# A change to a kernel

A Trainium2 kernel in raw Bass. Each change is traced through the code before it is run; then its result is given, and at the end why.

## The inputs

From the reference program:

~~~python
D_MODEL = 1024
BATCH = 1
SEQ = 512
DEPTH = 1
CTX_LEN = 256
GRID_W = 64
N_HEADS = 16
N_KV_HEADS = 4
GROUP = N_HEADS // N_KV_HEADS
HEAD_DIM = D_MODEL // N_HEADS
ATTN_WIDTH = N_HEADS * HEAD_DIM
KV_WIDTH = N_KV_HEADS * HEAD_DIM
WINDOW = 128
Q_BLOCK = 128
ROPE_BASE = 10000.0
CONV_WIDTH = D_MODEL
CONV_SIZE = 3
N_EXPERTS = 16
EXPERT_FF = D_MODEL
CAPACITY_FACTOR = 2
N_MOD = 6
IN_WIDTH = ATTN_WIDTH + 2 * KV_WIDTH + 3 * CONV_WIDTH + 2 * D_MODEL
EPS = 1e-6
NEG_INF = -1e30
GMLP_WIDTH = 768
GMLP_GROUPS = 4
GMLP_GROUP_DIM = GMLP_WIDTH // GMLP_GROUPS
GMLP_CHUNK = 128
HEAD_DIM_2 = 64
HEADS_PER_GROUP = 4
DILATED_GROUPS = ((128, 1), (512, 4), (2048, 16))
N_ATTN_GROUPS = 3
N_ATTN_HEADS = N_ATTN_GROUPS * HEADS_PER_GROUP
ATTN_WIDTH_2 = N_ATTN_HEADS * HEAD_DIM_2
ATTN_OUT_WIDTH = HEADS_PER_GROUP * HEAD_DIM_2
ATTN_BLOCK = 128
ROPE_THETA = 500000.0
ROT_DIM = HEAD_DIM_2 // 4
N_BRANCHES = 2
D_FF = 2816
CONV_WIDTH_2 = 3
_drawn_inputs = setup_inputs
def setup_inputs(seed=0):
    out = dict(first_inputs(seed))
    for name, value in second_inputs(seed + 1).items():
        if name != "x":
            out[name + "_2"] = value
    return out
def setup_inputs(seed=0):
    import zlib
    import numpy as np
    out = dict(_drawn_inputs(seed))
    spreads = {}
    factors = {'ctx': 3.696,
     'norm1_g': 5.212,
     'attn_sink': 8.0,
     'norm2_g': 6.415,
     'mix_norm_g_2': 4.801,
     'gmlp_norm_g_2': 8.0,
     'ffn_norm_g_2': 11.121,
     'conv_b_2': 31.946,
     'final_norm_g_2': 8.07}
    for name, (base, spread) in spreads.items():
        noise = np.random.default_rng([zlib.crc32(name.encode()), seed]).standard_normal(out[name].shape)
        drawn = base * np.exp(spread * noise) if base else spread * noise
        out[name] = jnp.asarray(drawn.astype(out[name].dtype))
    for name, factor in factors.items():
        out[name] = (out[name] * factor).astype(out[name].dtype)
    return out
~~~

## The kernel

This version passes the check below. Parts that the changes do not touch are left out, as marked.

~~~python
from contextlib import ExitStack
import numpy as np
import concourse.bass as bass
from concourse import mybir
P = 128
T = 512
D = 1024
L = 256
NE = 16
CAP = 64
FF = 2816
F32 = mybir.dt.float32
# ... lines 13 to 17 left out
AX = mybir.AxisListType
TWO_PI_INV = 0.15915494309189535
MAGIC = 12582912.0
C_COS, C_SIN, C_IOTA, C_FREQ, C_SIGN, C_ID = 0, 512, 1024, 1088, 1089, 1090
# ... lines 22 to 26 left out
def two_pi_parts():
    parts, rest = [], 2.0 * np.pi
# ... lines 29 to 34 left out
class Queues:
# ... lines 36 to 44 left out
    def wait(self, e, tokens):
        for t in tokens:
# ... lines 47 to 55 left out
            self.items[e].append(lambda sem=sem, value=value, e=e: self.eng[e].wait_ge(sem, value))
    def op(self, e, fn, *tokens, inc=True):
        self.wait(e, tokens)
        if inc:
            self.count[e] += 1
            sem = self.sem[e]
            self.items[e].append(lambda: fn(self.eng[e]).then_inc(sem, 1))
            return (e, sem, self.count[e])
        self.items[e].append(lambda: fn(self.eng[e]))
        return None
    def new_sem(self, name):
        return [name, self.ctx.enter_context(self.nc.semaphore(name)), 0]
    def dma(self, e, out, in_, s, *tokens):
        self.wait(e, tokens)
        s[2] += 16
        value, sem = s[2], s[1]
        self.items[e].append(lambda: self.eng[e].dma_start(out, in_).then_inc(sem, 16))
        return (s[0], sem, value)
    def load(self, out, in_, token):
        self.items["sp"].append(lambda: self.eng["sp"].dma_start(out, in_).then_inc(token[1], 16))
# ... lines 76 to 78 left out
def build(nc, a, out):
    with ExitStack() as top:
        q = Queues(nc, top)
        sc = ExitStack()
        def sb(name, cols, dt=F32, stack=top, parts=P):
            return stack.enter_context(nc.sbuf_tensor(name, [parts, cols], dt))
        ps = top.enter_context(nc.psum_tensor("ps", [P, 8 * 512], F32))
        def bank(b, lo=0, hi=512):
            return ps[:, b * 512 + lo:b * 512 + hi]
        free = {b: None for b in range(8)}
        def mm(o, l, r, start, stop, *tokens, inc=False):
            return q.op("pe", lambda e: e.matmul(o, l, r, start=start, stop=stop, skip_group_check=True),
                        *tokens, inc=inc)
        def tr(o, i, ident, *tokens, inc=False):
            return q.op("pe", lambda e: e.transpose(o, i, ident), *tokens, inc=inc)
        def act(o, i, f, *tokens, bias=None, scale=None, accum=None):
            kw = {}
            if bias is not None:
                kw["bias"] = bias
            if scale is not None:
                kw["scale"] = scale
            if accum is not None:
                kw["accum_out"] = accum
            return q.op("act", lambda e: e.activation(o, i, f, **kw), *tokens)
        def tt(o, x, y, op, *tokens, e="dve"):
            return q.op(e, lambda g: g.tensor_tensor(o, x, y, op), *tokens)
        def ts(o, x, s1, s2, op0, op1, *tokens, e="dve"):
            return q.op(e, lambda g: g.tensor_scalar(o, x, s1, s2, op0, op1), *tokens)
        def ts1(o, x, s1, op0, *tokens, e="dve"):
            return q.op(e, lambda g: g.tensor_scalar(o, x, s1, None, op0), *tokens)
        def stt(o, x, s, y, op0, op1, *tokens):
            return q.op("dve", lambda g: g.scalar_tensor_tensor(o, x, s, y, op0, op1), *tokens)
# ... lines 111 to 162 left out
        soon = []
# ... lines 164 to 170 left out
        lb = {"banks": [0, 1], "n": 0}
# ... lines 172 to 181 left out
        def lin_t(*args):
            for _ in lin_steps(*args):
                pass
        def lin_wide(s, hh, hl, N, evac, *tokens):
            ahead(s)
            nm = s.cols // P
# ... lines 188 to 202 left out
        def lin_steps(parts, hh, hl, N, evac, *tokens):
            nm = parts[0].cols // P
            tot = sum(s.nk for s in parts)
            bs = [None] * nm
            if len(parts) > 1:
                bs = [next_bank() for _ in range(nm)]
            base = 0
            for n, s in enumerate(parts):
                ahead(s)
                hi, lo, tok, i = s.split
                for m in range(nm):
                    if bs[m] is None:
                        bs[m] = next_bank()
                    o = bank(bs[m], 0, N)
                    for k in range(s.nk):
                        first, last = base + k == 0, base + k == tot - 1
                        c = slice(m * P, (m + 1) * P)
                        w = (free[bs[m]], tok) if k == 0 else ()
                        g = [t[base + k] if isinstance(t, dict) else t for t in tokens]
                        mm(o, hi[:, k, c], hh[:, base + k, 0:N], first, False, *w, *g)
                        mm(o, hi[:, k, c], hl[:, base + k, 0:N], False, False)
                        t = mm(o, lo[:, k, c], hh[:, base + k, 0:N], False, last,
                               inc=last or (k == s.nk - 1 and m == nm - 1))
                    if m == nm - 1:
                        wfree[i] = t
                    flush()
                    if last:
                        free[bs[m]] = evac(m, o, t)
                    yield
                base += s.nk
        def lin_units(s, hh, hl, N, evac, *tokens):
            prepare(s)
            hi, lo, tok, i = s.split
            for m in range(s.cols // P):
                b = next_bank()
                o = bank(b, 0, N)
                c = slice(m * P, (m + 1) * P)
                for k in range(s.nk):
                    g = [t[k] if isinstance(t, dict) else t for t in tokens]
                    mm(o, hi[:, k, c], hh[:, k, 0:N], k == 0, False, free[b], tok, *g)
                    mm(o, hi[:, k, c], hl[:, k, 0:N], False, False)
                    t = mm(o, lo[:, k, c], hh[:, k, 0:N], False, k == s.nk - 1, inc=k == s.nk - 1)
                    if k == s.nk - 1:
                        wfree[i] = t
                        free[b] = evac(m, o, t)
                        flush()
                    if k % 2:
                        advance()
                        if m == 0 and k == 1:
                            n = plan.index(s) + 1
                            if n < len(plan) and slabs.index(plan[n]) <= slabs.index(s) + 3:
                                soon.append(plan[n].steps)
                        yield
# ... lines 256 to 271 left out
        acc2 = sb("acc2", 512)
# ... lines 273 to 286 left out
        small = sb("small", 192)
        tb = sb("tb", 1540)
        state["tb"] = None
        X = sb("X", 4096)
        x_d = nc.dram_tensor("x_spill", (P, 4096), F32, kind="Internal").ap()
        s_sp = q.new_sem("s_sp")
# ... lines 293 to 302 left out
        ident = cst[:, C_ID:C_ID + 128]
        sc1 = ExitStack()
        wsp[:] = [[sb(f"wsp{i}{h}", 2048, F32R, sc1) for h in "hl"] for i in range(2)]
        H = sb("H", 8192, F32R, sc1)
# ... lines 307 to 311 left out
        tbr = sb("tbr", 512, F32R, sc1)
        mk = sb("mk", M_END1, BF16, sc1)
        Hh = H[:, 0:4096].rearrange("p (c t) -> p c t", t=T)
        Hl = H[:, 4096:8192].rearrange("p (c t) -> p c t", t=T)
# ... lines 316 to 345 left out
        free[0] = t_vt1
# ... lines 347 to 353 left out
        def mod_slab(s, n):
# ... lines 355 to 360 left out
            for h in range(2):
                t2 = tr(bank(b, 256 + 2 * h, 258 + 2 * h), mrow[:, h * P:(h + 1) * P], ident[0:2, 0:2], t,
                        inc=h == 1)
# ... lines 364 to 428 left out
        def apply(norm, src, gA, evac, *tokens, dst=None):
            N = norm.N
# ... lines 431 to 438 left out
        def split_to(hh, hl, done, gB=None, after=None):
            def f(c, o, t):
                N = o.shape[-1]
# ... lines 442 to 450 left out
        def sp_slab(w, k0, nk, c0, ncols=256):
# ... lines 452 to 502 left out
        free[5] = t_vt2
# ... lines 504 to 515 left out
        Q = KR[:, 6144:8192].rearrange("p (i t) -> p i t", t=T)
        Vx = V[:, 0:1024].rearrange("p (a n) -> p a n", n=256)
        Vc = V[:, 1024:1536].rearrange("p (a n) -> p a n", n=256)
        def twice(src, hi, lo, m, N, t):
            tr_ = tbr[:, 0:N]
            t0 = act(tr_, src, ACT.Copy, t, state.get("tbr"))
# ... lines 522 to 542 left out
        t_h = {}
        nx.tok = {0: state["tb"], 1: state["tb"]}
        apply(nx, Xv, gA1, split_to(Hh, Hl, t_h, sh1, after=t_ctx_done), t_gA)
# ... lines 546 to 549 left out
        def rope(o, t, cos, sin, mask, after):
# ... lines 551 to 553 left out
            t3 = tt(w, w, sin, ALU.mult, t1, t_cst, e="pool")
            t4 = tt(u, u, w, ALU.add, t2, t3, e="pool")
            return u, t4, t2
        t_kx = []
        def ev_k(m, o, t):
            u, t4, t2 = rope(o, t, cosT, sinT, half_turn, state.get("tb2"))
# ... lines 560 to 576 left out
        def scores(g, b, jj, t_q):
            lo_, hi_ = max(0, b - 1) * P, min(4, b + 2) * P
            W = hi_ - lo_
# ... lines 580 to 583 left out
            t_pn, S_ = [], {}
            for i in range(2):
                idx = 2 * jj + i
                h = 4 * g + idx
                if i:
                    w0, c0 = 4 * 512, 3 * 512 + 256
                else:
                    w0, c0 = 3 * 512 - W, 3 * 512
                S0, S1 = ps[:, w0:w0 + W], ps[:, c0:c0 + 256]
                qa = Q[:, idx, b * P:(b + 1) * P]
# ... lines 594 to 603 left out
            for i in range(2):
                h, S = S_[i]
                mx = sm[:, base + i:base + i + 1]
                t = q.op("dve", lambda e, mx=mx, S=S: e.reduce_max(mx, S, axis=AX.X), t, p_free[pn])
            for i in range(2):
                h, S = S_[i]
                mx, nm = sm[:, base + i:base + i + 1], sm[:, 16 + base + i:17 + base + i]
                su, es = sm[:, 32 + base + i:33 + base + i], sm[:, 48 + base + i:49 + base + i]
# ... lines 612 to 617 left out
        def normalise(job):
            g, b, jj, pn, lo_, nch, t_pn = job
            base, W, pb = 8 * pn, nch * P, pbuf[pn]
            for i in range(2):
                su, es = sm[:, 32 + base + i:33 + base + i], sm[:, 48 + base + i:49 + base + i]
# ... lines 623 to 625 left out
        def turn_p(job):
            g, b, jj, pn, lo_, nch, t_pn = job
# ... lines 628 to 630 left out
            for c0 in range(0, nt, 2):
                bk = 6 + (c0 // 2) % 2
                for c in range(c0, min(nt, c0 + 2)):
                    for i in range(2):
                        p0 = c * P if i == 0 else (c + 2) % nt * P
                        t = tr(bank(bk, (c - c0) * 256 + i * P, (c - c0) * 256 + (i + 1) * P),
                               pb[:, i, p0:p0 + P], ident, t_pn, free[bk],
                               inc=c == min(nt, c0 + 2) - 1 and i == 1)
# ... lines 639 to 645 left out
        def values(job):
            g, b, jj, pn, lo_, nch, t_pn, t_ev = job
            ob = bank(5, 0, P)
# ... lines 649 to 693 left out
        def q_units(g, m):
            def ev_q(_, o, t):
                u, t4, t2 = rope(o, t, cosT, sinT, half_turn, state.get("tb2"))
                def parts():
                    yield
                    t0 = act(tbr[:, :], u, ACT.Copy, t4, state.get("tbr"), scale=0.125)
                    for par in range(2):
                        r = slice(64 * par, 64 * par + 64)
                        i = 2 * m + par
                        t1 = act(Q[0:64, i, :], u[r, :], ACT.Copy, t4, state.get(("scores", m)), scale=0.125)
                    yield
                    for par in range(2):
                        r = slice(64 * par, 64 * par + 64)
                        i = 2 * m + par
                        t3 = stt(Q[64:128, i, :], u[r, :], 0.125, tbr[r, :].bitcast(F32), ALU.mult, ALU.subtract,
                                 t0, state.get(("scores", m)))
                    state["tbr"] = t3
                    state["tb2"] = [t1, t3]
                    t_q[g, m] = [t1, t3]
# ... lines 713 to 729 left out
        for _ in q_units(0, 0):
# ... lines 731 to 733 left out
        fill = fills()
        scored = turned = None
        for g in range(4):
            for n in range(8):
                new = scores(g, n % 4, n // 4, t_q[g, n // 4])
# ... lines 739 to 744 left out
                turned = turn_p(scored) if scored else None
# ... lines 746 to 748 left out
                scored = new
                next(fill, None)
        for _ in fill:
# ... lines 752 to 765 left out
        for c in range(8):
            t1 = act(yh[:, c, :], yf[:, c, :], ACT.Copy, t_y[c], state["scores"])
            t_ys[c] = tt(yl[:, c, :], yf[:, c, :], yh[:, c, :].bitcast(F32), ALU.subtract, t1, state["scores"])
        t_reload = q.dma("act", X[:, :], x_d, s_sp, t_ys[7], t_spill)
        t_conv = t_att
        lb["banks"] = [0, 1, 2, 3, 4, 5, 6]
        sg = tb[:, 0:1024].rearrange("p (m t) -> p m t", t=T)
        Mv = M[:, :].rearrange("p (c t) -> p c t", t=T)
        def gate_pair(sl, hh, hl, toks, put, Hh=Hh, Hl=Hl, hook=None):
            for n in range(len(sl)):
# ... lines 776 to 782 left out
                lin_t([sl[n][0]], Hh, Hl, T, ev_g)
                if hook and n == len(sl) - 1:
                    hook()
                lin_t([sl[n][1]], hh, hl, T, ev_p, toks)
# ... lines 787 to 793 left out
        t_gA2 = stt(gA2[:, :], modv[:, 32:40, 0], 1.0, n2g, ALU.add, ALU.mult, t_mod)
        g1c, sh2, g2c = modv[:, 16:24, 0], modv[:, 24:32, 0], modv[:, 40:48, 0]
        t_o = {}
        for c in range(8):
            t1 = act(yh[:, c, :], oT[:, c, :], ACT.Copy, t_gc, t_oT[c])
            t_o[c] = tt(yl[:, c, :], oT[:, c, :], yh[:, c, :].bitcast(F32), ALU.subtract, t1, t_gc)
        t_mh = {}
        def split_m(c):
            t1 = act(Hh[:, c, :], Mv[:, c, :], ACT.Copy, state["h_done"], t_m[c])
            t_mh[c] = tt(Hl[:, c, :], Mv[:, c, :], Hh[:, c, :].bitcast(F32), ALU.subtract, t1)
        posi = A[:, 2048:2560].bitcast(I32)
        s_pos = q.new_sem("s_pos")
        t_pos = q.dma("act", posi, a["positions_2"].to_broadcast([P, T]), s_pos, t_o[7])
        cos2, sin2 = cst[:, C_COS:C_COS + 512], cst[:, C_SIN:C_SIN + 512]
        ang, tn, nh, nl = (A[:, 512 * i:512 * i + 512] for i in range(4))
        def trig():
            t = cp(ang, posi, t_pos, t_o[7])
            t = ts1(ang, ang, cst[:, C_FREQ:C_FREQ + 1], ALU.mult, t, t_cst)
            yield
            t = ts1(tn, ang, TWO_PI_INV, ALU.mult, t)
            yield
            t = ts1(tn, tn, MAGIC, ALU.add, t)
            yield
            t = ts1(tn, tn, MAGIC, ALU.subtract, t)
            yield
            t = ts(nh, tn, 1.0 / 2048, MAGIC, ALU.mult, ALU.add, t)
            yield
            t = ts(nh, nh, MAGIC, 2048.0, ALU.subtract, ALU.mult, t)
            yield
            t = tt(nl, tn, nh, ALU.subtract, t)
            yield
            for cpart in two_pi_parts():
                for nn in (nh, nl):
                    t = stt(ang, nn, -cpart, ang, ALU.mult, ALU.add, t)
                    yield
            t = ts(ang, ang, float(np.float32(3.1415925)), float(np.float32(-3.1415925)), ALU.min, ALU.max, t)
            yield
# ... lines 831 to 834 left out
            t_sn = ts1(sin2, sin2, cst[:, C_SIGN:C_SIGN + 1], ALU.mult, t_cs)
# ... lines 836 to 838 left out
        def put_second(c, o, s, t, tg):
            t = tt(s, o, s, ALU.mult, t, tg)
            for _ in range(4):
                next(trig_steps, None)
# ... lines 843 to 852 left out
        for _ in trig_steps:
            pass
# ... lines 855 to 868 left out
        rx.append((sb("rx6", 2048, F32, sc2), q.new_sem("slotx6")))
# ... lines 870 to 875 left out
        aft_v = [t_att, state["tb2"], state["tbr"], state["scores"]]
# ... lines 877 to 888 left out
        for pr in range(8):
# ... lines 890 to 892 left out
            for k in range(4):
                for e in (2 * pr, 2 * pr + 1):
                    s_exp.setdefault((e, "d"), []).append(xslab(wd[e], 2 * k))
        s_wr = q.new_sem("s_wr")
        t_wr = q.dma("act", wr[:, :].rearrange("p (k e) -> p k e", e=16),
# ... lines 898 to 901 left out
        for k in range(8):
            t = mm(ps[0:16, 5 * 512:5 * 512 + 1], wrv[:, k, :], sh2[:, k:k + 1], k == 0, k == 7, t_wr, t_mod,
                   free[5], inc=k == 7)
        lbias = small[0:16, 96:97]
        t_lb = free[5] = cp(lbias, ps[0:16, 5 * 512:5 * 512 + 1], t)
# ... lines 907 to 909 left out
        lb["banks"] = [0, 1, 2, 3]
        rt = {}
        def turn_x(c):
            b = 4 + c % 2
            for i in range(4):
                t = tr(bank(b, i * P, (i + 1) * P), Xv[:, c, i * P:(i + 1) * P], ident, t_X[c], free[b], inc=i == 3)
            v = bank(b).rearrange("p (i d) -> p i d", d=P)
            hi, lo = (h[:, :, c * P:(c + 1) * P] for h in htv)
            t0 = act(hi, v, ACT.Copy, t, t_ga)
            rt["ht"] = free[b] = tt(lo, v, hi.bitcast(F32), ALU.subtract, t0, t_ga)
            rt["lg"] = mm(ps[0:16, 6 * 512:7 * 512], wrgv[:, c, :], Xv[:, c, :], c == 0, c == 7, t_wrg,
                          free[6], inc=c == 7)
        for n in range(4):
            def ev_o(m, o, t):
                c = 2 * n + m
                t_X[c] = stt(Xv[:, c, :], o, g1c[:, c:c + 1], Xv[:, c, :], ALU.mult, ALU.add, t, t_reload)
                n2.add(c, Xv[:, c, :], t_X[c])
                late.append(lambda: turn_x(c))
                return t_X[c]
            lin_t([s_wo[n]], Hh, Hl, T, ev_o, t_mh)
        t_p1 = wfree[s_wo[3].split[3]]
        last_p1.append(t_p1)
# ... lines 932 to 937 left out
        t = tt(lgT, ps[0:16, 6 * 512:7 * 512], rs[0:16, :], ALU.mult, rt["lg"], n2.done, last_p1)
        free[6] = t
        t = ts1(lgT, lgT, lbias, ALU.add, t, t_lb)
        b = 4
        for i in range(4):
            t = tr(bank(b, i * 16, i * 16 + 16), lgT[:, i * P:(i + 1) * P], ident[0:16, 0:16], t, free[b], inc=i == 3)
        af3 = af[:, 0:64].rearrange("p (i e) -> p i e", e=16)
        lg = bank(b, 0, 64).rearrange("p (i e) -> p i e", e=16)
        mx4, sm4 = small[:, 64:68], small[:, 68:72]
        t = q.op("dve", lambda e: e.reduce_max(mx4, lg, axis=AX.X), t)
        t = tt(af3, lg, mx4.unsqueeze(2).to_broadcast([P, 4, 16]), ALU.subtract, t, aft_v)
        free[b] = t
        t = act(af[:, 0:64], af[:, 0:64], ACT.Exp, t)
        t = q.op("dve", lambda e: e.reduce_sum(sm4, af3, axis=AX.X), t)
        t = q.op("dve", lambda e: e.reciprocal(sm4, sm4), t)
        t_af = tt(af3, af3, sm4.unsqueeze(2).to_broadcast([P, 4, 16]), ALU.mult, t)
        for i in range(4):
            t = tr(ps[0:16, 6 * 512 + i * P:6 * 512 + (i + 1) * P], af[:, i * 16:(i + 1) * 16], ident, t_af, free[6],
                   inc=i == 3)
        for i in range(4):
            t2 = tr(bank(5, i * P, (i + 1) * P), rs[:, i * P:(i + 1) * P], ident, n2.done, free[5], inc=i == 3)
        t3 = act(rth[:, :], bank(5), ACT.Copy, t2, last_p1)
        wk = [XE[0:16, 2048:2560], XE[0:16, 2560:3072]]
        sel, slo = XE[0:16, 3072:3584], XE[0:16, 3584:4096]
        m8 = small[0:16, 72:80]
        t = cp(wk[0], ps[0:16, 6 * 512:7 * 512], t, last_p1)
        free[6] = t
# ... lines 965 to 968 left out
        t = ts1(sel, wk[0], 0.0, ALU.is_lt, t)
# ... lines 970 to 972 left out
        t_rt = free[5] = tt(rtl[:, :], bank(5), rth[:, :].bitcast(F32), ALU.subtract, t3, aft_v)
        for i in range(4):
            t = tr(bank(6, i * 16, (i + 1) * 16), slo[:, i * P:(i + 1) * P], ident[0:16, 0:16], t_slo, free[6],
                   inc=i == 3)
        t_slt = cp(slt[:, :], bank(6, 0, 64), t, aft_v)
        free[6] = t_slt
# ... lines 979 to 987 left out
        def gather(part4):
# ... lines 989 to 993 left out
            for i in range(4):
                for part in (rth, rtl):
                    t = mm(bank(b, 0, 256), part[:, i * P:(i + 1) * P], Gq[:, i, :], i == 0 and part is rth,
                           i == 3 and part is rtl, t_rt, tg, free[b], inc=i == 3 and part is rtl)
            t_r = free[b] = act(Rs, bank(b, 0, 256), ACT.Copy, t, t_R[0])
            for c in range(8):
                b = next_bank()
                for i in range(4):
                    for part in range(2):
                        t = mm(bank(b, 0, 256), htv[part][:, i, c * P:(c + 1) * P], Gq[:, i, :],
                               i == 0 and part == 0, i == 3 and part == 1, t_ht, tg, free[b],
                               inc=i == 3 and part == 1)
                o = XEb[n][:, c, :]
                free[b] = stt(o, bank(b, 0, 256), gA2[:, c:c + 1], Rs, ALU.mult, ALU.mult, t, t_r,
                              t_e.get(4 * part4 - 5), t_slt)
                t_xe[part4, c] = act(o, o, ACT.Identity, free[b], bias=sh2[:, c:c + 1])
            t_R[0] = [free[b]]
            t_Gf[part4] = t
        lb["banks"] = [0, 1, 2, 3]
# ... lines 1013 to 1015 left out
        def gate_rows(pr):
            g4 = gr[:, :].rearrange("p (i e j) -> p i e j", e=2, j=64)
            t0 = onehot(g4, 2 * pr, 2, gr_st["free"])
            t0 = tt(g4, g4, af3[:, :, 2 * pr:2 * pr + 2].unsqueeze(3).to_broadcast([P, 4, 2, 64]), ALU.mult, t0)
            def pe():
                for i in range(4):
                    t = tr(bank(7, i * P, (i + 1) * P), gr[:, i * P:(i + 1) * P], ident, t0, free[7], inc=i == 3)
# ... lines 1023 to 1034 left out
        def expert(e):
            n = e % 2
            res = {}
            for which, b in (("g", n), ("u", 2 + n)):
                for k in range(8):
                    s = s_exp[e, which][k // 2]
                    for h in range(2):
                        t = mm(bank(b)[64 * h:64 * h + 64, :], XEb[e // 4 % 2][:, k, e % 4 * 64:(e % 4 + 1) * 64],
                               s.raw[:, k % 2, h * 512:(h + 1) * 512], k == 0, k == 7,
                               s.token, free[b], t_xe[e // 4, k], inc=k % 2 == 1 and h == 1)
                    s.released = t
                res[which] = t
            t_e[e] = t
            t1 = act(sil[n], bank(n), ACT.Silu, res["g"], sil_free[n])
            free[n] = t1
            t2 = tt(hsv[n], bank(2 + n), sil[n], ALU.mult, t1, res["u"], hs_free[n])
# ... lines 1051 to 1053 left out
        def turn(e, t2):
            n = e % 2
            for c in range(4):
                t = tr(bank(4, c * P, (c + 1) * P), hsv[n][:, c * P:(c + 1) * P], ident, t2, free[4], inc=c == 3)
# ... lines 1058 to 1061 left out
        def down(pr, toks):
            for k in range(8):
                for dh in range(2):
                    for n in range(2):
                        s = s_exp[2 * pr + n, "d"][k // 2]
                        t = mm(bank(5 + dh)[64 * n:64 * n + 64, :], hTv[n][:, k % 4, k // 4, :],
                               s.raw[:, k % 2, dh * 512:(dh + 1) * 512], k == 0, k == 7,
                               s.token, toks[n], free[5 + dh],
                               inc=(k % 2 == 1 and dh == 1) or k == 7)
# ... lines 1071 to 1075 left out
            t2 = act(Yv[n][:, 512:1024], bank(6), ACT.Copy, t, Y_free[n])
# ... lines 1077 to 1079 left out
        def combine(pr, bs=(7,), hook=None):
            for c in range(8):
                b = bs[c % len(bs)]
                t = mm(bank(b), Yv[pr % 2][:, c * P:(c + 1) * P], GT[:, (pr % 2) * 512:(pr % 2) * 512 + 512], True, True,
                       t_Y[pr], gated[pr], free[b],
                       inc=True)
                free[b] = t_X2[c] = stt(Xv[:, c, :], bank(b), g2c[:, c:c + 1], Xv[:, c, :], ALU.mult, ALU.add, t)
# ... lines 1087 to 1090 left out
        for pr in range(8):
# ... lines 1092 to 1096 left out
            if pr in (1, 2, 4):
                lb["banks"] = [1, 3, 5, 6]
# ... lines 1099 to 1120 left out
        free[0] = t
# ... lines 1122 to 1128 left out
        H = sb("H2", 8192, F32R, sc3)
        Hh = H[:, 0:4096].rearrange("p (c t) -> p c t", t=T)
        Hl = H[:, 4096:8192].rearrange("p (c t) -> p c t", t=T)
# ... lines 1132 to 1134 left out
        def sp3(w, k0, nk, c0, ncols=256):
            s = slab(rows(w, k0, nk, c0, ncols), nk, ncols, pool=slots)
            plan.append(s)
# ... lines 1138 to 1142 left out
        s_qk2, s_g1 = [], []
        for jj in range(2):
            s_qk2.append([[sp3(w_in2, 0, 8, o + 256 * g + 128 * jj, 128) for o in (1536, 2304)] for g in range(3)])
            s_g1 += [sp3(w_in2, 0, 8, 4864 + 256 * n) for n in (2 * jj, 2 * jj + 1)]
# ... lines 1147 to 1150 left out
        for half in range(2):
            o0 = 1408 * half
            ups = []
            for n in range(6):
                w = 256 if n < 5 else 128
                ups.append((sp3(wup, 0, 8, o0 + 256 * n, w), sp3(wup, 0, 8, FF + o0 + 256 * n, w)))
            s_up.append(ups)
            s_dn.append([(sp3(wdn, 11 * half, 6, 256 * n), sp3(wdn, 11 * half + 6, 5, 256 * n)) for n in range(4)])
        lb["banks"] = [0, 1, 2, 3, 4, 5, 6, 7]
        gg = gA1
        t_gg = tt(gg[:, :], fng, mixg, ALU.mult, t_rs2)
        t_h = {}
# ... lines 1163 to 1165 left out
        apply(nf, Xv, gg, split_to(Hh, Hl, t_h, after=p2), t_gg)
        t_N = {}
        for c in range(8):
            t_N[c] = stt(Xv[:, c, :], Xv[:, c, :], fng[:, c:c + 1], rs1, ALU.mult, ALU.mult, state["apply"], t_Xr[c])
        state["tb"].append(t_N[7])
        scm = ExitStack()
        M2 = sb("M2", 4096, F32, scm)
        Mv = M2[:, :].rearrange("p (c t) -> p c t", t=T)
# ... lines 1174 to 1186 left out
        t_gl = q.dma("act", gb[:, :], a["gmlp_norm_g_2"].to_broadcast([P, 768]), s_g, p2)
        t_gl = q.dma("act", ws[:, :].rearrange("p (g s) -> p g s", s=P), a["w_spatial_2"][0].rearrange("g t s -> t g s"), s_g)
        t_gl = q.dma("act", bs[:, :], a["b_spatial_2"].rearrange("o g t -> o (g t)").to_broadcast([P, 512]), s_g)
        t_ws = []
        for g in range(4):
            t_ws.append(q.op("pool", lambda e, g=g: e.affine_select(
                out=ws[:, g * P:(g + 1) * P], in_=ws[:, g * P:(g + 1) * P], compare_op=ALU.is_ge, fill=0.0,
# ... lines 1194 to 1197 left out
        for n in range(3):
# ... lines 1199 to 1202 left out
            if n:
                lin_t([s_u[n]], Hh, Hl, T, ev_gu, t_h)
            else:
                lin_wide(s_u[n], Hh, Hl, T, ev_gu, t_h)
        b = next_bank()
        for g in range(4):
            t = tr(bank(b, g * P, (g + 1) * P), ws[:, g * P:(g + 1) * P], ident, t_ws[g], free[b], inc=g == 3)
        t_wsT = cp(wsT[:, :], bank(b), t, p2)
        free[b] = t_wsT
        t_v = {}
        for n in range(3):
            def ev_gv(i, o, t):
                t_v[i] = act(vgv[:, i, 256 * n:256 * n + 256], o, ACT.Gelu, t, p2)
                return t_v[i]
            lin_n(s_va[n], Hh, Hl, [slice(i * P, (i + 1) * P) for i in range(4)], ev_gv, t_h)
        rv = small[:, 80:84]
        t_vn = {}
        for i in range(4):
            t = act(tb[:, 0:768], vgv[:, i, :], ACT.Square, t_v[i], state["tb"], accum=rv[:, i:i + 1])
            t = ts(rv[:, i:i + 1], rv[:, i:i + 1], 1.0 / 768, 1e-6, ALU.mult, ALU.add, t)
            t = act(rv[:, i:i + 1], rv[:, i:i + 1], ACT.Sqrt, t)
            t = q.op("dve", lambda e, i=i: e.reciprocal(rv[:, i:i + 1], rv[:, i:i + 1]), t)
            t_vn[i] = stt(vgv[:, i, :], vgv[:, i, :], rv[:, i:i + 1], gb[:, :], ALU.mult, ALU.mult, t, t_gl)
        t_ya = {}
        tbf = {}
        for c in range(6):
            b = next_bank()
            pieces = {0: [(0, 128, 0)], 1: [(0, 64, 0), (64, 64, 1)], 2: [(0, 128, 1)]}[c % 3]
            for i in range(4):
                for p0, np_, dg in pieces:
                    g = 2 * (c // 3) + dg
                    o = ps[p0:p0 + np_, b * 512 + i * P:b * 512 + (i + 1) * P]
                    t = mm(o, vgv[:, i, c * P + p0:c * P + p0 + np_], wsT[:, g * P:(g + 1) * P], True, True,
                           free[b], t_vn[i], t_wsT, inc=i == 3)
            o = tb[:, (c % 2) * 512:(c % 2) * 512 + 512]
            tm = []
            for p0, np_, dg in pieces:
                g = 2 * (c // 3) + dg
                r = slice(p0, p0 + np_)
                tm.append(tt(o[r, :].rearrange("p (i t) -> p i t", t=P), bank(b)[r, :].rearrange("p (i t) -> p i t", t=P),
                             bs[r, g * P:(g + 1) * P].unsqueeze(1).to_broadcast([np_, 4, P]), ALU.add, t, t_gl,
                             t_vn[3], tbf.get(c % 2)))
            free[b] = tm
            t0 = tbf[c % 2] = tt(ugv[:, c, :], ugv[:, c, :], o, ALU.mult, tm, t_u[c])
            t1 = act(yahv[:, c, :], ugv[:, c, :], ACT.Copy, t0, p2)
            t_ya[c] = tt(yalv[:, c, :], ugv[:, c, :], yahv[:, c, :].bitcast(F32), ALU.subtract, t1, p2)
        state["tb"] = [t_vn[3], tbf[0], tbf[1]]
        scg.close()
        prev.clear()
        t_m = {}
        def put_a(c, o, s, t, tg):
            t_m[c] = tt(Mv[:, c, :], o, s, ALU.mult, t, tg, p2)
            return t_m[c], t_m[c]
        gate_pair(s_g0, yahv, yalv, t_ya, put_a, Hh=Hh, Hl=Hl)
        state["tb"] = [prev[("sg", 0)], prev[("sg", 1)]]
        t_gm = [wfree[s_g0[3][1].split[3]], state["tb"]]
        scy.close()
        m2_d = nc.dram_tensor("m2_spill", (P, 4096), F32, kind="Internal").ap()
        t_xs = q.dma("act", x_d, X[:, :], s_sp, [t_N[c] for c in range(8)], t_reload)
        t_ms = q.dma("act", m2_d, M2[:, :], s_sp, [t_m[c] for c in range(8)])
        scm.close()
        t_gm = [t_gm, t_ms]
        scm = ExitStack()
        ybh = sb("ybh", 1024, F32R, scm)
        ybl = sb("ybl", 1024, F32R, scm)
        sca = ExitStack()
        q2 = sb("q2", 3072, F32R, sca)
        k2h = sb("k2h", 3072, F32R, sca)
        k2l = sb("k2l", 3072, F32R, sca)
        va = sb("va", 1024, F32, sca)
        vr = sb("vr", 2048, F32, sca)
        mk2 = sb("mk2", M_END2, BF16, sca)
        idb2 = sb("idb2", 128, BF16, sca)
        tbr2 = sb("tbr2", 512, F32R, sca)
        pp = sb("pp", 1536, F32, sca)
        pT2 = sb("pT2", 1536, F32, sca)
        s_mask2 = q.new_sem("s_mask2")
        t_mask2 = q.dma("pool", mk2[:, :], a["const_c"], s_mask2, t_gm)
        t_idb2 = cp(idb2[:, :], ident, t_gm)
        turn8 = list(range(8, 16)) + list(range(8)) + list(range(16, 32))
        q2v = q2[:, :].rearrange("p (g i t) -> p g i t", g=3, i=2)
        k2hv = k2h[:, :].rearrange("p (g i t) -> p g i t", g=3, i=2)
        k2lv = k2l[:, :].rearrange("p (g i t) -> p g i t", g=3, i=2)
        ropes = {"tb": state["tb"], "tbr": None, "scores": None}
        def rope2(o, t):
            w, u = tb[:, 0:512], tb[:, 512:1024]
            t1 = q.op("dve", lambda e: e.stream_shuffle(w, o, turn8), t, ropes["tb"], t_gm)
            t2 = tt(u, o, cos2, ALU.mult, t, ropes["tb"], t_cs)
            t3 = tt(w, w, sin2, ALU.mult, t1, t_sn, e="pool")
            t4 = tt(u, u, w, ALU.add, t2, t3, e="pool")
            return u, t4, t2
        vav = va[:, :].rearrange("p (i n) -> p i n", n=256)
        vrv = vr[:, :].rearrange("p (r g n) -> p r g n", r=4, g=2)
        t_v2 = []
        lin_n(s_v2[0], Hh, Hl, [slice(i * P, (i + 1) * P) for i in range(4)],
              lambda i, o, t: t_v2.append(act(vav[:, i, :], o, ACT.Copy, t, t_gm)) or t_v2[-1], t_h)
        for g in range(2):
            lin_n(s_v2[1 + g], Hh, Hl, [slice(r, T, 4) for r in range(4)],
                  lambda r, o, t, g=g: t_v2.append(act(vrv[:, r, g, :], o, ACT.Copy, t, t_gm)) or t_v2[-1], t_h)
        pT2v = pT2[:, :].rearrange("p (c i n) -> p c i n", c=6, i=2)
        ppv = pp[:, :].rearrange("p (i n) -> p i n", n=768)
        ybhv = ybh[:, :].rearrange("p (c t) -> p c t", t=T)
        yblv = ybl[:, :].rearrange("p (c t) -> p c t", t=T)
        t_yb = {}
        used2 = {"p": t_gm, "pT": t_gm}
        sg1 = Xv
# ... lines 1309 to 1365 stand in the diff
                t_pn[i] = ts1(ppv[:, i, :], ppv[:, i, :], su, ALU.mult, t)
            return t_pn
        def turn2(t_pn):
            t_ev = []
            for c0 in (0, 2, 4):
# ... lines 1371 to 1395 stand in the diff
                def ev(m, o, t):
# ... lines 1397 to 1437 stand in the diff
        ml = MH[:, 4096:8192].rearrange("p (c t) -> p c t", t=T)
        t_mh = {}
        t_h_done = wfree[:]
        def put_b(c, o, t):
            s_ = sg1[:, c, :]
            t0 = tt(s_, o, s_, ALU.mult, t, t_sg1[c])
            t = tt(s_, Mv[:, c, :], s_, ALU.add, t0, t_mr)
            t1 = act(mh[:, c, :], s_, ACT.Copy, t, p3)
            t_mh[c] = tt(ml[:, c, :], s_, mh[:, c, :].bitcast(F32), ALU.subtract, t1, p3, e="pool")
            return t0
        lin_t([s_bb], ybhv, yblv, T, put_b, t_y2)
        t_reload = q.dma("act", X[:, :], x_d, s_sp, t_mh[7], t_xs)
        t_ga = t_h_done
        t_X3 = {}
        lb["banks"] = [0, 1, 2, 3, 4, 5, 6]
        n3 = Norm(7, tb[:, 1024:1536])
        for n in range(4):
            def ev_o2(m, o, t):
                c = 2 * n + m
                t_X3[c] = tt(Xv[:, c, :], o, Xv[:, c, :], ALU.add, t, t_reload)
                n3.add(c, Xv[:, c, :], t_X3[c])
                return t_X3[c]
            if n:
                lin_t([s_wo2[n]], mh, ml, T, ev_o2, t_mh)
            else:
                lin_wide(s_wo2[n], mh, ml, T, ev_o2, t_mh)
        t_wo2 = wfree[s_wo2[3].split[3]]
        t_h3 = {}
        n3.root(tb[:, 1024:1536])
        apply(n3, Xv, ffng, split_to(Hh, Hl, t_h3, after=t_ga), t_X3[7])
        scm.close()
        scf = ExitStack()
        hfh = sb("hfh", 5632, F32R, scf)
        hfl = sb("hfl", 5632, F32R, scf)
        hfhv = hfh[:, :].rearrange("p (c t) -> p c t", t=T)
        hflv = hfl[:, :].rearrange("p (c t) -> p c t", t=T)
        as_ = sb("as_", 2 * 514, F32, scf)
        av = as_[:, :].rearrange("p (m t) -> p m t", t=514)
        ac = sb("ac", 1024, F32, scf)
        acv = ac[:, :].rearrange("p (m t) -> p m t", t=T)
        t_a0 = q.op("pool", lambda e: e.memset(av[:, :, 0:2], 0.0), t_wo2)
        prev.clear()
        hf_free = t_wo2
        for half in range(2):
            t_hf = {}
            for n in range(6):
                def ev_a(m, o, t):
                    c = 11 * half + 2 * n + m
                    z = av[:, m, :]
                    t0 = act(z[:, 2:514], o, ACT.Copy, t, t_a0, prev.get(("cv", m)), t_wo2)
                    y = acv[:, m, :]
                    t = ts1(y, z[:, 0:512], cw2[:, c:c + 1], ALU.mult, t0, prev.get(("g", m)), t_wo2)
                    t = stt(y, z[:, 1:513], cw2[:, 22 + c:23 + c], y, ALU.mult, ALU.add, t)
                    t = stt(y, z[:, 2:514], cw2[:, 44 + c:45 + c], y, ALU.mult, ALU.add, t)
                    prev[("cv", m)] = t
                    prev[("a", m)] = act(y, y, ACT.Gelu, t, bias=cb2[:, c:c + 1])
                    return t0
                def ev_v(m, o, t):
                    c = 2 * n + m
                    y = acv[:, m, :]
                    t0 = tt(y, y, o, ALU.mult, t, prev[("a", m)])
                    t1 = act(hfhv[:, c, :], y, ACT.Copy, t0, hf_free)
                    t2 = tt(hflv[:, c, :], y, hfhv[:, c, :].bitcast(F32), ALU.subtract, t1, hf_free)
                    prev[("g", m)] = t2
                    t_hf[c] = t2
                    return t0
                (lin_t if n or half else lambda p, *r: lin_wide(p[0], *r))([s_up[half][n][0]], Hh, Hl, T, ev_a, t_h3)
                lin_t([s_up[half][n][1]], Hh, Hl, T, ev_v)
            n4 = Norm(7, tb[:, 1024:1536])
            for n in range(4):
                def ev_d(m, o, t):
                    c = 2 * n + m
                    t_X3[c] = tt(Xv[:, c, :], o, Xv[:, c, :], ALU.add, t, state["apply"])
                    if half:
                        n4.add(c, Xv[:, c, :], t_X3[c])
                    return t_X3[c]
                lin_t(list(s_dn[half][n]), hfhv, hflv, T, ev_d, t_hf)
            hf_free = wfree[s_dn[half][3][1].split[3]]
# ... lines 1516 to 1525 left out
        for c0 in (0, 4):
            for i in range(4):
                b = next_bank()
                for c in range(c0, c0 + 4):
                    t = tr(bank(b, (c - c0) * P, (c - c0 + 1) * P), Xv[:, c, i * P:(i + 1) * P], ident, t_F[c],
                           free[b], inc=c == c0 + 3)
                o = ov[:, i, c0 * P:c0 * P + 512]
                t = cp(o, bank(b), t, hf_free) if i % 2 else act(o, bank(b), ACT.Copy, t, hf_free)
                free[b] = t
                tk_out.append((i, c0, t))
        sc3.close()
        for s in slabs:
            toks = [s.after] if s.after else []
            if s.prev is not None:
                toks.append(s.prev.released)
                assert s.prev.released is not None
            q.wait("sp", [t for t in toks if t is not None])
            dst = s.slot[0][:, 0:s.nk * s.cols].rearrange("p (k n) -> p k n", n=s.cols)
            q.load(dst, s.src, s.token)
        for i, c0, te in tk_out:
            c = slice(c0 * P, c0 * P + 512)
            t = q.dma("sp", out[0, i * P:(i + 1) * P, c], ov[:, i, c], s_out, te)
# ... lines 1548 to 1550 left out
        def _(e):
            q.emit("sp")
        @block.scalar
        def _(e):
            q.emit("act")
        @block.vector
        def _(e):
            q.emit("dve")
        @block.gpsimd
        def _(e):
            q.emit("pool")
        @block.tensor
        def _(e):
# ... lines 1564 to 1596 left out
def kernel(**inputs):
    import concourse.bacc as _bacc
    from concourse.bass_utils import run_bass_kernel_spmd as _run
# ... lines 1600 to 1609 left out
~~~

## The check

Each version is built for the chip and then run in the instruction-level simulator with its race detector on. The run must end, and the outputs must be finite and agree with the reference within bounds. A version can fail by a data race, a semaphore race, a deadlock, NaN or inf, wrong values, a read of memory that it has not written, or a refusal by the build. The simulator fills memory that was never written with NaN and refuses most reads of bytes that still belong to an earlier tile.

## Change 1, to the kernel above

~~~diff
--- before.py
+++ after.py
@@ -1309,57 +1309,69 @@
         t_sg1 = {}
         def queries(g, o, t):
             u, t4, t2 = rope2(o, t)
-            t0 = act(tbr2[:, :], u, ACT.Copy, t4, ropes["tbr"], t_gm, scale=0.125)
-            for i in range(2):
-                r = slice(64 * i, 64 * i + 64)
-                t1 = act(q2v[0:64, g, i, :], u[r, :], ACT.Copy, t4, ropes["scores"], t_gm, scale=0.125)
-                t3 = stt(q2v[64:128, g, i, :], u[r, :], 0.125, tbr2[r, :].bitcast(F32), ALU.mult, ALU.subtract,
-                         t0, ropes["scores"], t_gm)
-            ropes["tb"], ropes["tbr"] = [t1, t3], t3
-            t_qk.append([t1, t3])
+            def parts():
+                yield
+                t0 = act(tbr2[:, :], u, ACT.Copy, t4, ropes["tbr"], t_gm, scale=0.125)
+                for i in range(2):
+                    r = slice(64 * i, 64 * i + 64)
+                    t1 = act(q2v[0:64, g, i, :], u[r, :], ACT.Copy, t4, ropes["scores"], t_gm, scale=0.125)
+                yield
+                for i in range(2):
+                    r = slice(64 * i, 64 * i + 64)
+                    t3 = stt(q2v[64:128, g, i, :], u[r, :], 0.125, tbr2[r, :].bitcast(F32), ALU.mult, ALU.subtract,
+                             t0, ropes["scores"], t_gm)
+                ropes["tb"], ropes["tbr"] = [t1, t3], t3
+                t_qk.append([t1, t3])
+            soon.append(parts())
             return t2
         def keys(g, o, t):
             u, t4, t2 = rope2(o, t)
-            t0 = act(tbr2[:, :], u, ACT.Copy, t4, ropes["tbr"], t_gm)
-            for i in range(2):
-                r = slice(64 * i, 64 * i + 64)
-                for half in (slice(0, 64), slice(64, 128)):
-                    t1 = act(k2hv[half, g, i, :], u[r, :], ACT.Copy, t4, ropes["scores"], t_gm)
-                    t3 = tt(k2lv[half, g, i, :], u[r, :], tbr2[r, :].bitcast(F32), ALU.subtract, t0,
-                            ropes["scores"], t_gm)
-            ropes["tb"], ropes["tbr"] = [t1, t3], t3
-            t_qk.append([t1, t3])
+            def parts():
+                yield
+                t0 = act(tbr2[:, :], u, ACT.Copy, t4, ropes["tbr"], t_gm)
+                for i in range(2):
+                    r = slice(64 * i, 64 * i + 64)
+                    for half in (slice(0, 64), slice(64, 128)):
+                        t1 = act(k2hv[half, g, i, :], u[r, :], ACT.Copy, t4, ropes["scores"], t_gm)
+                yield
+                for i in range(2):
+                    r = slice(64 * i, 64 * i + 64)
+                    for half in (slice(0, 64), slice(64, 128)):
+                        t3 = tt(k2lv[half, g, i, :], u[r, :], tbr2[r, :].bitcast(F32), ALU.subtract, t0,
+                                ropes["scores"], t_gm)
+                ropes["tb"], ropes["tbr"] = [t1, t3], t3
+                t_qk.append([t1, t3])
+            soon.append(parts())
             return t2
         def scores2(r, jj):
-            res = []
             for i in range(2):
-                sbk = 2 + 2 * i
-                S0 = bank(sbk)
+                s0, s1 = (4 * 512, 3 * 512 + 256) if i else (2 * 512, 3 * 512)
+                S0 = ps[:, s0:s0 + 512]
                 qa = q2v[:, 0, i, r:T:4]
-                mm(S0, qa, k2hv[:, 0, i, :], True, False, t_qk, free[sbk], free[sbk + 1])
+                mm(S0, qa, k2hv[:, 0, i, :], True, False, t_qk, free[2 + 2 * i], free[3])
                 mm(S0, qa, k2lv[:, 0, i, :], False, False)
                 mm(S0, idb2[:, :], mk2[:, M2_0 + 3 - r:M2_0 + 515 - r], False, True, t_mask2, t_idb2)
                 for g in (1, 2):
-                    S1 = bank(sbk + 1, (g - 1) * P, g * P)
+                    S1 = ps[:, s1 + (g - 1) * P:s1 + g * P]
                     qa = q2v[:, g, i, r:T:4]
                     mm(S1, qa, k2hv[:, g, i, r:T:4], True, False)
                     mm(S1, qa, k2lv[:, g, i, r:T:4], False, False)
                     mo = M2_1 if g == 1 else M2_2
                     t = mm(S1, idb2[:, :], mk2[:, mo:mo + P], False, True, inc=g == 2)
-                res.append(t)
             ropes["scores"] = t
-            return res
-        def softmax2(toks):
             t_pn = []
+            S_ = [ps[:, 1024:1792], ps[:, 1792:2560]]
             for i in range(2):
-                sbk = 2 + 2 * i
-                S = ps[:, sbk * 512:sbk * 512 + 768]
+                mx = small[:, 96 + i:97 + i]
+                t = q.op("dve", lambda e, mx=mx, S=S_[i]: e.reduce_max(mx, S, axis=AX.X), t)
+            for i in range(2):
                 mx, nm, su = small[:, 96 + i:97 + i], small[:, 98 + i:99 + i], small[:, 100 + i:101 + i]
-                t = q.op("dve", lambda e, mx=mx, S=S: e.reduce_max(mx, S, axis=AX.X), toks[i])
                 t = ts1(nm, mx, -1.0, ALU.mult, t, used2["p"])
-                t = act(ppv[:, i, :], S, ACT.Exp, t, used2["p"], bias=nm, accum=su)
-                free[sbk] = free[sbk + 1] = t
-                t_pn.append(t)
+                t1 = act(ppv[:, i, :], S_[i], ACT.Exp, t, used2["p"], bias=nm, accum=su)
+                free[2 + 2 * i] = free[3] = t1
+                t_pn.append(t1)
+            return t_pn
+        def normalise2(t_pn):
             for i in range(2):
                 su = small[:, 100 + i:101 + i]
                 t = q.op("dve", lambda e, su=su: e.reciprocal(su, su), t_pn[i])
@@ -1371,25 +1383,26 @@
                 bk = 6 + (c0 // 2) % 2
                 for c in (c0, c0 + 1):
                     for i in range(2):
+                        p0 = c * P if i == 0 else (c + 2) % 6 * P
                         t = tr(bank(bk, (c - c0) * 256 + i * P, (c - c0) * 256 + (i + 1) * P),
-                               ppv[:, i, c * P:(c + 1) * P], ident, t_pn, free[bk], inc=c == c0 + 1 and i == 1)
+                               ppv[:, i, p0:p0 + P], ident, t_pn, free[bk], inc=c == c0 + 1 and i == 1)
                 t2 = act(pT2[:, c0 * 256:c0 * 256 + 512], bank(bk), ACT.Copy, t, used2["pT"])
                 free[bk] = t2
                 t_ev.append(t2)
             used2["p"] = t
             return t_ev
         def values2(r, jj, t_ev):
-            ob = bank(1, 0, P)
+            ob = bank(5, 0, P)
             for c in range(6):
                 for i in range(2):
                     col = (2 * jj + i) * 64
                     vv = vav[:, c, col:col + 64] if c < 4 else vrv[:, r, c - 4, col:col + 64]
                     t = mm(ob[64 * i:64 * i + 64, :], vv, pT2v[:, c, i, :], c == 0, c == 5, t_ev[c // 2], t_v2,
-                           free[1], inc=c == 5 and i == 1)
+                           free[5], inc=c == 5 and i == 1)
             used2["pT"] = t
             t1 = act(ybhv[:, jj, r:T:4], ob, ACT.Copy, t, t_gm)
             t = tt(yblv[:, jj, r:T:4], ob, ybhv[:, jj, r:T:4].bitcast(F32), ALU.subtract, t1, t_gm)
-            free[1] = t
+            free[5] = t
             t_yb[jj] = t
         def gates1():
             for n in range(4):
@@ -1397,41 +1410,50 @@
                     c = 2 * n + m
                     t_sg1[c] = act(sg1[:, c, :], o, ACT.Sigmoid, t, t_xs)
                     return t_sg1[c]
-                yield from lin_steps([s_g1[n]], Hh, Hl, T, ev)
+                yield from lin_units(s_g1[n], Hh, Hl, T, ev)
         fill = gates1()
         scored = turned = None
+        lb["banks"] = [0, 1]
         for jj in range(2):
-            lb["banks"] = [0, 1]
             t_qk = []
             for g in range(3):
-                lin_t([s_qk2[jj][g][0]], Hh, Hl, T, lambda m, o, t, g=g: queries(g, o, t), t_h)
-                lin_t([s_qk2[jj][g][1]], Hh, Hl, T, lambda m, o, t, g=g: keys(g, o, t), t_h)
-                if g == 0 and turned:
+                for _ in lin_units(s_qk2[jj][g][0], Hh, Hl, T, lambda m, o, t, g=g: queries(g, o, t), t_h):
+                    pass
+                if turned and g < 2:
                     values2(*turned)
-                    turned = scored[:2] + (turn2(scored[2]),)
+                    turned = scored[:2] + (turn2(scored[2]),) if scored else None
                     scored = None
-                if g == 1 and turned:
-                    values2(*turned)
-                    turned = None
-            lb["banks"] = [0]
+                for _ in lin_units(s_qk2[jj][g][1], Hh, Hl, T, lambda m, o, t, g=g: keys(g, o, t), t_h):
+                    pass
+            for _ in range(4):
+                next(fill)
             for r in range(4):
                 toks = scores2(r, jj)
+                next(fill, None)
+                next(fill, None)
+                toks = normalise2(toks)
                 if turned:
                     values2(*turned)
-                turned = scored[:2] + (turn2(scored[2]),) if scored else None
-                scored = (r, jj, softmax2(toks))
-                next(fill)
+                turned = None
+                new = (r, jj, toks)
+                if r < 3 or jj == 0:
+                    next(fill, None)
+                turned = scored
+                scored = new
+                if turned:
+                    turned = turned[:2] + (turn2(turned[2]),)
+        for _ in fill:
+            pass
         values2(*turned)
         values2(*(scored[:2] + (turn2(scored[2]),)))
-        for _ in fill:
-            pass
+        t_sc = ropes["scores"]
         sca.close()
         t_y2 = t_yb
         p3 = [t_yb[1], used2["pT"], t_gm, ropes["tb"]]
         state["tb"] = ropes["tb"]
         M2 = sb("M2b", 4096, F32, scm)
         Mv = M2[:, :].rearrange("p (c t) -> p c t", t=T)
-        t_mr = q.dma("act", M2[:, :], m2_d, s_sp, t_ms, p3)
+        t_mr = q.dma("act", M2[:, :], m2_d, s_sp, t_ms, t_sc)
         lb["banks"] = [0, 1, 2, 3, 4, 5, 6, 7]
         MH = sb("MH", 8192, F32R, scm)
         mh = MH[:, 0:4096].rearrange("p (c t) -> p c t", t=T)
~~~

### Trace

1. Hunks in order.
- `queries`/`keys`: the copies into `tbr2`, `q2v`, `k2hv`, `k2lv` and the updates of `ropes["tb"]`, `ropes["tbr"]`, `t_qk` move into generators on `soon`.
- `scores2`: S0 is bank 2 (i=0) or bank 4 (i=1); S1 is bank 3, columns 0:256 or 256:512. Max and Exp are merged in; `normalise2` is split off.
- `turn2`: for i=1 the source is chunk `(c+2)%6`.
- `values2`: bank 1 becomes bank 5.
- `gates1` and the projections use `lin_units`; banks stay [0, 1]; the loop order changes.
- `t_mr` waits on `t_sc` in place of `p3`.

2. Score layout. i=0: S = ps 1024:1792 = bank 2 (1024:1536) then 1536:1792, matching s1 = 1536. i=1: s1 = 1792, S1 covers 1792:2048, S0 covers 2048:2560, and S = 1792:2560. So `ppv[:,1,:]` holds g1, g2, then four group-0 chunks. With p0 = (c+2)%6·128, c=0..3 takes chunks 2..5 (group 0) and c=4,5 takes chunks 0,1 (g1, g2). This matches `vav` for c<4 and `vrv[..., c-4]` after. The indices agree.

3. Written bits in bank 3. Four groups share the bank. Each runs start, add, add in program order before the next begins, so a later `start=True` clears bits only of finished groups and leaves data. The Trainium skill, PSUM — Partial Sum Buffer, states that first_mm clears bits and not data. In `values2` the two interleaved groups use partitions 0:64 and 64:128, which are different quadrants. Closed.

4. Bank collisions on banks 2 to 4. The first `reduce_max` waits on the last score matmul `t`, and matmuls complete in program order. The DVE chain is max0, max1, `nm0`, each waiting on the previous `t`. Exp0 waits on `nm0`, so both DVE reads of bank 3 are complete before ScalarE touches it. The next `scores2` waits at i=0 on `free[2]` (Exp0) and `free[3]` (Exp1). Ordered.

5. `small` statistics. `t` after the loop's `ts1` for i=1 chains from `nm0`. Does `nm` for r+1 overwrite a bias still being read? It follows max(r+1), which follows matmuls that wait on Exp1(r). The accumulator `su` is written by Exp(r+1), which waits on `used2["p"]`; that order is followed in step 6.

6. Loop run by hand, jj=0, with `ppv` a single buffer of 2×768.
- r=0: `scores2(0)` issues Exp(0) into `ppv`, waiting on `used2["p"]` = `t_gm`. `normalise2` scales `ppv` in place on DVE. `turned` is None. Then `turned = scored` = None and `scored = (0,0,toks0)`. No `turn2` is issued.
- r=1: `scores2(1)` issues `act(ppv[:, i, :], S_[i], ACT.Exp, t, used2["p"], ...)`. `used2["p"]` is still `t_gm`, because only `turn2` sets it and `turn2(0)` has not been called. `normalise2(1)` runs. Only afterwards does `turned = scored` = job 0 hold, and `turn2(toks0)` is issued.

The old order had `turn2(scored)` before `softmax2(toks)`, so Exp(r) waited on the transposes of r−1. That wait is now gone.

7. Does anything else order Exp(1) against the users of `ppv` for r=0? The waits of Exp0(1) are `nm0(1)` on DVE and `t_gm`.
- Against `normalise2(0)`: those DVE ops come earlier on the DVE queue than `nm0(1)`. The counting semaphore value of `nm0(1)` includes their increments, so that pair is covered.
- Against `turn2(0)`: its transposes read `ppv[:, i, p0:p0+P]` and wait on `t_pn` = toks0 (the `ts1` of `normalise2(0)`) and `free[6]`, `free[7]`. They stand on the PE queue after the matmuls of `scores2(1)` and the three fill steps of r=1. Exp(1) writes the same bytes and does not wait on them.

8. Do the transposes wait indirectly on Exp(1) and `normalise2(1)`? PE waits between them come from the fill matmuls: `free[b]` for banks 0/1, `tok` and split tokens.
- `lin_units` yields at k=1,3,5,7, four yields per m. The four `next(fill)` before the r loop finish n=0, m=0, whose sigmoid is on ACT before Exp(0).
- r=0 consumes three yields (m=1, k up to 5).
- r=1 consumes k=6,7 of m=1, with its sigmoid issued after Exp(1). It then consumes k=0,1 and k=2,3 of n=1, m=0, whose bank was freed by the earlier sigmoid of n=0, m=0.
- `free[6]` and `free[7]` date from before the attention.

No printed wait ties `turn2(0)` to Exp(1). The weight-split token of `prepare`/`advance` is in lines left out. If that token sits on ACT or DVE after Exp(1), it could add an edge to Exp(1). It is unlikely to cover the later in-place `ts1` of `normalise2(1)` in every trip.

9. Other trips. At r=2, Exp(2) waits on `used2["p"]` from `turn2(0)`, not `turn2(1)`, which is issued after `normalise2(2)`. The same gap repeats at r=3, and at r=1..3 of jj=1. At r=3 of jj=1 only two fill steps lie between. After the loop, `turn2(3)` reads `ppv` written by Exp(3), which is the correct pairing. Whichever way the accesses fall, `turn2(r−1)` reads either r's probabilities or a mix. So the values are wrong even if a hidden edge serialises them.

10. Deferred `parts()`. `rope2` for `keys(g)` reads `ropes["tb"]` inside `evac` at k=7. The `parts()` of `queries(g)` was appended at k=7 of the previous unit. `advance()` runs at k=7 of that unit, then at k=1 and k=3 of the next. If each call steps once, three steps complete the generator before the next `evac`. `advance` is left out. The four `next(fill)` calls give four more `advance()` calls, so the parts of keys g=2 are drained before `scores2` reads `t_qk`. For jj=1 the writes to `q2v` wait on `ropes["scores"]`. No fault is shown here.

11. Fill count. There are 4×2×4 = 32 yields. jj=0 takes 4+12 = 16, and jj=1 takes 4+11 = 15, so the unguarded `next(fill)` calls never exhaust the generator. Fill pauses after yield 16, at the end of a unit, so no open group holds bank 0 or 1 while the projections run.

12. `t_mr`. `M2b` is allocated after `sca.close()` and reuses the start of that range: 16 KiB over `q2` (12 KiB) and the first 4 KiB of `k2h`. Their last readers are the score matmuls, and `t_sc` is the last of these. Their writers precede it through `t_qk`. On that placement the wait closes. Any fault there would come later than step 7.

13. Weighing. The first fault is at jj=0, r=1. ScalarE's Exp and DVE's scaling overwrite `ppv` while `turn2(0)` on TensorE has not read it, and no printed semaphore joins the two. The race detector should report this before outputs are compared. Wrong values rank second, and apply only if unseen split tokens happen to order every trip. The forecast is a data race on `pp`.

Verdict before the run: it fails with a data race (chance of passing: 3 in 100).

### Result

The version failed with a data race.

~~~text
RaceCondition: Single-core race (core 0)
WRITE(pp) without proper synchronization with prior op READ(pp) which is PE instruction #5676, but this WRITE is only synchronized with PE instructions through #5657.
Prior Instruction I-12481 :  PE Matmult wait:S[s_dve]>=1163 out=[dt.float32@ps_set+3072:[[4096, 128], [1, 128]]] in=[dt.float32@cst_set+1090:[[1218, 128], [1, 128]], dt.float32@pp_set:[[1536, 128], [1, 128]]] start_tensor_calc=True stop_tensor_calc=True is_transpose=True tile_size=(128, 128) tile_position=(0, 0) 
Current Instruction I-2087 : ACT Activation wait:S[s_dve]>=1166 out=[dt.float32@pp_set:[[1536, 128], [1, 768]], dt.float32@small_set+100:[[192, 128], [1, 1]]] in=[dt.float32@ps_set+1024:[[4096, 128], [1, 768]], dt.float32@small_set+98:[[192, 128], [1, 1]], 1, 0] func=ActivationFunctionType.Exp  update:S[s_act]++1
~~~

## Trying a fix

Steps 6 and 7 found it. PE #5676 is `turn2(0)` transposing `pp`, waiting for `s_dve` 1163; Exp0(1), I-2087, waits only for 1166 (`nm0`), with PE known through #5657. `turn2` must set `used2["p"]` before `scores2`; reordering needs no second buffer.

~~~diff
--- before.py
+++ after.py
@@ -1429,18 +1429,13 @@
                 next(fill)
             for r in range(4):
+                if turned:
+                    values2(*turned)
+                turned = scored[:2] + (turn2(scored[2]),) if scored else None
                 toks = scores2(r, jj)
                 next(fill, None)
                 next(fill, None)
-                toks = normalise2(toks)
-                if turned:
-                    values2(*turned)
-                turned = None
-                new = (r, jj, toks)
+                scored = (r, jj, normalise2(toks))
                 if r < 3 or jj == 0:
                     next(fill, None)
-                turned = scored
-                scored = new
-                if turned:
-                    turned = turned[:2] + (turn2(turned[2]),)
         for _ in fill:
             pass
~~~

Every Exp now waits on the last transpose of the previous probabilities, and `values2` still precedes the `turn2` that rewrites `pT2`. Each job is turned and used once, the state after r=3 is unchanged, and fill steps and space stay equal. No wait cycle appears. The remaining risk is a fault hidden later: the deferred parts at jj=1, which rest on the left-out `advance`, or the earlier `t_mr`. Chance of passing: 86 in 100.

The patched version passed the check.

The pass confirms that the reordered loop closes the race on `pp`, and nothing else showed; it was not run on a chip. The patch cures the fault but orders more than needed: the score matmuls now queue behind the previous job's transposes too, where only Exp had to wait. That gives up the lead of the score matmuls over `turn2`, which the code had before the change as well. The merged Exp, bank layout and deferred copies stay. The forecast's risk about `advance` rested on left-out lines.

## Why change 1 failed

The rule comes from the Trainium skill, Trainium Architecture — The Big Picture: engines run in parallel and only semaphores order them. Before the change, `turn2(scored[2])` stood ahead of `softmax2(toks)`, so the token in `used2["p"]` was current whenever Exp was issued. On a chip (not run), a late transpose would read the next trip's values.

The trace in hindsight. Steps 6 and 7 decided it. Step 9 is false at "Whichever way the accesses fall, `turn2(r−1)` reads either r's probabilities or a mix". A transpose that runs before Exp(r) reads the correct values of r−1, and the message lists the transpose as the prior access. Step 13 is false in the same way where it says that the overwrite comes while `turn2(0)` "has not read it": the missing wait allows that order, but in this run the reported transpose had already read `pp`.

The message settles the doubt in step 8: in the simulator the transpose ran before the Exp, so no hidden split token held it behind the Exp. The fill counts of step 11 (32, 16, 15) recount correctly.

Step 10 rested on the left-out `advance`, and step 12 on an assumed placement of `M2b`. The patched version keeps the deferred `parts()` and the wait on `t_sc` and passed, so the check found no fault in either. The pass does not show how `advance` steps or where `M2b` lies.

To carry over. When a change moves a producer ahead of the previous trip's consumer in a hand-pipelined loop, check at each trip which value the "buffer free" token holds when the write is issued. If the consumer that sets it has not been issued yet, that token does not protect the single buffer, and something else must order the write after the consumer's read.
